# A change to a kernel

A Trainium2 kernel in raw Bass. Each change is traced through the code before it is run; then its result is given, and at the end why.

## The inputs

From the reference program:

~~~python
D_MODEL = 1024
BATCH = 1
SEQ = 512
DEPTH = 1
DEC_BATCH = 8
DEC_SEQ = 4
PAST_LEN = 4096
PAGE_SIZE = 128
CHUNK = 128
D_A = D_MODEL
H_A = 4
DH_A = D_A // H_A
D_RNN = D_MODEL
H_B = 8
BLK_B = D_RNN // H_B
CONV_W = 4
LRU_C = 8.0
N_GROUPS = 4
E_PER_GROUP = 8
N_EXPERTS = N_GROUPS * E_PER_GROUP
D_EXPERT = 256
TOP_K_INNER = 2
EPS = 1e-6
D_IN = 2 * D_A + D_RNN + 2 * D_MODEL
SPLITS = (D_A, 2 * D_A, 2 * D_A + D_RNN, 2 * D_A + D_RNN + D_MODEL)
kernel_name = 'hybrid_gmlp_rglru_hmoe_step'
_drawn_inputs = setup_inputs
def setup_inputs(seed: int = 0) -> dict:
    key = jax.random.key(seed)
    ks = jax.random.split(key, 32)
    f32 = jnp.float32
    nrm = lambda k, shape, scale: jax.random.normal(k, shape, f32) * scale
    a_c = jax.random.uniform(ks[10], (DEPTH, D_RNN), f32, 0.9, 0.999)
    a0 = a_c ** (1.0 / LRU_C)
    return {
        'x_prompt': nrm(ks[0], (BATCH, SEQ, D_MODEL), 1.0),
        'x_sample': nrm(ks[1], (DEC_BATCH, DEC_SEQ, D_MODEL), 1.0),
        'state_lru_h': nrm(ks[2], (DEPTH, DEC_BATCH, D_RNN), 0.5),
        'state_conv': nrm(ks[3], (DEPTH, DEC_BATCH, CONV_W - 1, D_RNN), 1.0),
        'norm1': 1.0 + nrm(ks[4], (DEPTH, D_MODEL), 0.05),
        'w_in': nrm(ks[5], (DEPTH, D_MODEL, D_IN), D_MODEL ** -0.5),
        'ln_g': 1.0 + nrm(ks[6], (DEPTH, D_A), 0.05),
        'ln_b': nrm(ks[7], (DEPTH, D_A), 0.05),
        'w_s': nrm(ks[8], (DEPTH, H_A, CHUNK, CHUNK), CHUNK ** -0.5),
        'b_s': 1.0 + nrm(ks[9], (DEPTH, H_A, CHUNK), 0.1),
        'conv_w': nrm(ks[11], (DEPTH, CONV_W, D_RNN), CONV_W ** -0.5),
        'conv_b': nrm(ks[12], (DEPTH, D_RNN), 0.02),
        'lru_lambda': jnp.log(a0) - jnp.log1p(-a0),
        'w_rg_a': nrm(ks[13], (DEPTH, H_B, BLK_B, BLK_B), BLK_B ** -0.5),
        'b_rg_a': nrm(ks[14], (DEPTH, H_B, BLK_B), 0.02),
        'w_rg_x': nrm(ks[15], (DEPTH, H_B, BLK_B, BLK_B), BLK_B ** -0.5),
        'b_rg_x': nrm(ks[16], (DEPTH, H_B, BLK_B), 0.02),
        'w_out': nrm(ks[17], (DEPTH, D_MODEL, D_MODEL), D_MODEL ** -0.5),
        'norm2': 1.0 + nrm(ks[18], (DEPTH, D_MODEL), 0.05),
        'w_route_group': nrm(ks[19], (DEPTH, D_MODEL, N_GROUPS), D_MODEL ** -0.5),
        'b_route_group': nrm(ks[20], (DEPTH, N_GROUPS), 0.01),
        'w_route_expert': nrm(ks[21], (DEPTH, D_MODEL, N_EXPERTS), D_MODEL ** -0.5),
        'b_route_expert': nrm(ks[22], (DEPTH, N_EXPERTS), 0.01),
        'w_gate': nrm(ks[23], (DEPTH, N_EXPERTS, D_MODEL, D_EXPERT), D_MODEL ** -0.5),
        'w_up': nrm(ks[24], (DEPTH, N_EXPERTS, D_MODEL, D_EXPERT), D_MODEL ** -0.5),
        'w_down': nrm(ks[25], (DEPTH, N_EXPERTS, D_EXPERT, D_MODEL), D_EXPERT ** -0.5),
        'norm_f': 1.0 + nrm(ks[26], (D_MODEL,), 0.05),
    }
def setup_inputs(seed=0):
    import zlib
    import numpy as np
    out = dict(_drawn_inputs(seed))
    spreads = {}
    factors = {'b_rg_a': 5.34, 'b_rg_x': 5.368, 'b_route_group': 8.0, 'b_route_expert': 3.867}
    for name, (base, spread) in spreads.items():
        noise = np.random.default_rng([zlib.crc32(name.encode()), seed]).standard_normal(out[name].shape)
        drawn = base * np.exp(spread * noise) if base else spread * noise
        out[name] = __import__('jax').numpy.asarray(drawn.astype(out[name].dtype))
    for name, factor in factors.items():
        out[name] = (out[name] * factor).astype(out[name].dtype)
    return out
~~~

## The kernel

This version passes the check below. Parts that the changes do not touch are left out, as marked.

~~~python
from contextlib import ExitStack
import concourse.bass as bass
from concourse import mybir
P = 128
D = 1024
KT = D // P
SEQ = 512
NT = SEQ // P
DB, DS = 8, 4
S = DB * DS
TA = SEQ + S
TILES = NT + 1
# ... lines 13 to 15 left out
NE = NG * EG
NL = NG + NE
FE = 256
CAP = 64
PAIRS = NE // 2
MAXCHUNK = -(-TA // CAP)
EXTRA = 2 * TA // CAP
HEAD = 12
TAIL = PAIRS - HEAD
XC_ = EXTRA + TAIL
# ... lines 26 to 37 left out
READ = (1, 0, 2, NT - 1)
# ... lines 39 to 43 left out
FIRST = 1
KEPT = HEAD - 1
GATED = 6
SWAP = range(7, PAIRS - 1)
N_EXTRA, N_ORDER = 1, 1 + EXTRA
N_NEED, N_COUNT, N_KEPT = N_ORDER + PAIRS, N_ORDER + PAIRS + 1, N_ORDER + PAIRS + 2
# ... lines 50 to 78 left out
def build(nc, x, wmix, wgate, chan, wst, bs, rows, wr, br, wmoe, y, vp, vs, st):
# ... lines 80 to 83 left out
    K = 1024
    BASE = -(-nc.sbuf_base // 64) * 64
    GU = KT * 512
    EW = GU + 2 * D
    wslot = [[at(f"wslot{q}{s}", (first + s * 24) * K, [P, EW]) for s in range(2)]
# ... lines 89 to 118 left out
    colh = at("colh", R_T + 2560, [P, 2, TILES, PAIRS], BF16)
    toks = at("toks", R_T + 2880, [P, 2, 2, TILES, 2, PAIRS], BF16)
    pick = at("pick", R_T + 4160, [P, 2, TILES, NE])
    rsk = at("rsk", R_T + 5440, [P, 3, 2, TILES, PAIRS], BF16)
# ... lines 123 to 127 left out
    R_E = R_W + 16 * K
    xg = at("xg", R_E, [P, D])
    xgT = at("xgT", R_E + 4 * K, [P, KT, P])
    yo = at("yo", R_E + 8 * K, [P, D])
    hs = at("hs", R_E + 12 * K, [P, FE])
    hm = at("hm", R_E + 13 * K, [P, FE])
    hT = at("hT", R_E + 14 * K, [P, 2, P])
# ... lines 135 to 145 left out
    ident = small("ident", [P, P])
    ones = small("ones", [P, P], F32)
# ... lines 148 to 215 left out
    rt = small("rt", [P, PAIRS])
    rtx = small("rtx", [P, XC_])
    idx = small("idx", [P, 2, PAIRS], U32)
# ... lines 219 to 222 left out
    warm = small("warm", [P, 1])
# ... lines 224 to 229 left out
    with ExitStack() as ctx:
        ps = ctx.enter_context(nc.psum_tensor("ps", [P, 8, 512], F32))
# ... lines 232 to 237 left out
        part_in = [[[sem(f"part{n}_in{q}{s}") for s in range(2)] for q in range(3)] for n in range(3)]
        ahead_in = sem("ahead_in")
        last_in = [sem("last_in0"), sem("last_in1")]
        last_gu_in = [sem("last_gu_in0"), sem("last_gu_in1")]
# ... lines 242 to 247 left out
        y_out = sem("y_out")
# ... lines 249 to 254 left out
        held = sem("held")
# ... lines 256 to 327 left out
        xgT_sb = sem("xgT_sb")
# ... lines 329 to 331 left out
        gu_mm = sem("gu_mm")
        silu_done = sem("silu_done")
        hm_ready = sem("hm_ready")
        hT_mm = sem("hT_mm")
        hT_sb = sem("hT_sb")
        pair_mm = sem("pair_mm")
        yo_sb = sem("yo_sb")
# ... lines 339 to 366 left out
        PARTS = ((0, GU // 2), (GU // 2, GU), (GU, EW))
        LAST_GU = ((GU // 2, 3 * GU // 4), (3 * GU // 4, GU))
        LAST_DOWN = ((GU, GU + D), (GU + D, EW))
# ... lines 370 to 372 left out
        PE_TILE, PE_BANK = NT - 1, 0
        LGB, TABB, TOTB, WARMB = (3, 3, 3, 3, 1), 0, 5, 2
        HT_BANK = (3, 2)
# ... lines 376 to 384 left out
        def _(sp_):
# ... lines 386 to 413 left out
            def expert_part(q, s, n, part):
                lo, hi = PARTS[part]
                e.dma_start(wslot[q][s][:, lo:hi], wmoe[n][:, lo:hi]).then_inc(part_in[part][q][s], 16)
            def next_units(j):
                for p in range(4):
                    e.wait_ge(lo_ready, j * 4 + (8 + p + 1))
                    e.sem_inc(held, 1)
                    e.wait_ge(sproj, j + 1)
                    e.sem_inc(held, 1)
                    e.dma_start(raw[:, p, :, :], wmix[bass.ds(j * 4 + (12 + p), 1)].rearrange("a p k c -> (a p) k c")).then_inc(raw_in[p], 16)
# ... lines 424 to 477 left out
            e.dma_start(at0[:], wmoe[0][:, GU // 2:GU].rearrange("p (n c) -> p n c", n=4)).then_inc(part_in[1][0][0], 16)
# ... lines 479 to 481 left out
            def refill_part(q, count, number, part):
                lo, hi = PARTS[part]
                e.wait_ge((gu_half, gu_mm, pair_mm)[part], count)
                e.sem_inc(held, 1)
                for s in range(2):
                    e.dma_start(wslot[q][s][:, lo:hi], wmoe[bass.ds(number + s, 1), :, lo:hi].rearrange(
                        "a p c -> (a p) c")).then_inc(part_in[part][q][s], 16)
# ... lines 489 to 491 left out
            for n in range(3):
                e.wait_ge(gu_first, n + 1)
                for s in range(2):
                    e.dma_start(wslot[0][s][:, n * 512:n * 512 + 512], wmoe[12 + s][:, n * 512:n * 512 + 512]).then_inc(first_in, 16)
            e.wait_ge(gu_half, 1)
            for s in range(2):
                e.dma_start(wslot[0][s][:, 1536:2048], wmoe[12 + s][:, 1536:2048]).then_inc(part_in[0][0][s], 16)
            e.wait_ge(gu_mm, 1)
            e.dma_start(wslot[0][1][:, GU // 2:GU], wmoe[7][:, GU // 2:GU]).then_inc(part_in[1][0][1], 16)
# ... lines 501 to 506 left out
            nx = e.value_load(nxi[0:1, 0:1], min_val=0, max_val=EXTRA)
# ... lines 508 to 511 left out
            def further(count, m):
                refill(2, count, e.value_load(nxi[0:1, bass.ds(m + N_EXTRA, 1)], min_val=0, max_val=NE - 2))
            need = e.value_load(nxi[0:1, N_NEED:N_NEED + 1], min_val=0, max_val=1)
            with e.If(need > 0):
                further(HEAD, 0)
            with e.If(nx > 1):
                with e.Fori(1, nx) as m:
                    further(m + HEAD, m)
            refill(2, nx + HEAD, order(14))
            def last_half(lo, hi, signals):
                for s in range(2):
                    e.dma_start(wslot[0][s][:, lo:hi], wmoe[NE - 2 + s][:, lo:hi]).then_inc(signals[s], 16)
            e.wait_ge(gu_half, nx + (HEAD + 1))
            e.sem_inc(held, 1)
            last_half(*PARTS[0], part_in[0][0])
            e.wait_ge(gu_mm, nx + (HEAD + 1))
            e.sem_inc(held, 1)
            last_half(*LAST_GU[0], part_in[1][0])
            last_half(*LAST_GU[1], last_gu_in)
            e.wait_ge(pair_mm, nx + (HEAD + 1))
            e.sem_inc(held, 1)
            last_half(*LAST_DOWN[0], part_in[2][0])
            last_half(*LAST_DOWN[1], last_in)
            e.wait_ge(pair_mm, nx + (PAIRS - 2))
            e.sem_inc(held, 1)
# ... lines 537 to 540 left out
            e.wait_ge(y_out, nx * 16 + 16 * PAIRS)
            e.sem_inc(held, 1)
# ... lines 543 to 553 left out
        def _(g):
            own = Steps(g, pool_s)
            g.memset(bdiag[:], 0.0).then_inc(masks, 1)
            own.then(g.memset(ident[:], 0.0))
            g.affine_select(out=ident[:], in_=ident[:], compare_op=ALU.not_equal, fill=1.0, base=0,
# ... lines 559 to 566 left out
            g.memset(ones[:], 1.0).then_inc(masks, 1)
# ... lines 568 to 584 left out
            with g.Fori(1, KT) as j:
                g.wait_ge(gates_mm, FIRST + j)
                g.dma_start(gw[:], wgate[bass.ds(j, 1)].rearrange("a p w c -> (a p) w c")).then_inc(gw_in, 16)
            g.wait_ge(unit_done, STEPS)
            def gather_at(offsets):
                g.indirect_dma_start(
                    out=xg[:, :], out_offset=None, in_=xnd,
                    in_offset=bass.IndirectOffsetOnAxis(ap=offsets, axis=0),
                    bounds_check=TA - 1, oob_is_err=False).then_inc(xg_in, 16)
            def gather(table, column, count):
                g.tensor_copy(colg[:], table[:, 0, column]).then_inc(colg_copied, 1)
                g.wait_ge(colg_copied, count)
                g.sem_inc(held, 1)
                gather_at(colg[:, 0:1])
            def scatter_at(offsets):
                g.indirect_dma_start(
                    out=ytok, out_offset=bass.IndirectOffsetOnAxis(ap=offsets, axis=0),
                    in_=yo[:, :], in_offset=None, bounds_check=2 * TA - 1, oob_is_err=False).then_inc(y_out, 16)
            def scatter(table, column, count):
                g.wait_ge(yo_sb, FIRST + count)
                g.sem_inc(held, 1)
                g.tensor_copy(coly[:], table[:, 1, column]).then_inc(coly_copied, 1)
                g.wait_ge(coly_copied, count)
                g.sem_inc(held, 1)
# ... lines 609 to 614 left out
            scatter_at(idx[:, 1, PAIRS - 1:PAIRS])
            g.wait_ge(xgT_mm, FIRST + 1)
            gather(idx, slice(1, 2), 1)
            def rows_of_passes(a, b):
                with g.Fori(a, b) as G:
                    g.wait_ge(xgT_mm, FIRST + G + 2)
                    g.sem_inc(held, 1)
                    gather(idx, bass.ds(G + 2, 1), G + 2)
                    scatter(idx, bass.ds(G, 1), G + 1)
            rows_of_passes(0, SWAP[0] - 2)
            g.wait_ge(swapped, 1)
            rows_of_passes(SWAP[0] - 2, HEAD - 2)
            g.wait_ge(extra_ready, 1)
            nx = g.value_load(nxi[0:1, 0:1], min_val=0, max_val=EXTRA)
            for n in (HEAD - 2, HEAD - 1):
                g.wait_ge(xgT_mm, FIRST + n + 2)
                gather(idxx, slice(n + 2 - HEAD, n + 3 - HEAD), n + 2)
                scatter(idx, slice(n, n + 1), n + 1)
            with g.Fori(0, nx + (TAIL - 2)) as m:
                g.wait_ge(xgT_mm, FIRST + m + (HEAD + 2))
                g.sem_inc(held, 1)
                gather(idxx, bass.ds(m + 2, 1), m + (HEAD + 2))
                scatter(idxx, bass.ds(m, 1), m + (HEAD + 1))
            g.wait_ge(yo_sb, FIRST + nx + (PAIRS - 1))
            g.sem_inc(held, 1)
            scatter_at(idx[:, 1, PAIRS - 2:PAIRS - 1])
        @block.scalar
        def _(a):
            own = Steps(a, act_s)
            for first_one in (sproj_sb, xr_ev, u_ev, ga_ev, gates_ev, yo_sb, hT_sb):
                a.sem_inc(first_one, FIRST)
            def split_hi(n, slot, hslot, count):
                a.wait_ge(raw_in[slot], count)
                a.activation(WH[hslot], raw[:, slot, :, :].rearrange("p k c -> p (k c)"),
                             ACT.Copy).then_inc(hi_ready, 1)
            def v_hi(n):
# ... lines 651 to 653 left out
                a.activation(VH[n % 4], raw[:, n % RAW, :, :].rearrange("p k c -> p (k c)"),
                             ACT.Copy).then_inc(hi_ready, 1)
            a.wait_ge(ss_ready, 1)
            own.then(a.activation(rstd[:], ss[:], ACT.Sqrt))
            def x_hi(t):
                for b in range(2):
                    a.wait_ge(xT_ready, 2 * t + b + 1)
                    a.activation(xh[:, 4 * b:4 * b + 4, t * P:(t + 1) * P],
                                 ps[:, TB[2 * t + b], :].rearrange("p (k c) -> p k c", k=4), ACT.Copy).then_inc(xh_ready, 1)
# ... lines 663 to 666 left out
            def x_root(t):
                r = rowsof(t)
                a.wait_ge(sq_ready, 2 * t + 1)
                a.activation(rstd[0:r, t:t + 1], ss[0:r, t:t + 1], ACT.Sqrt, scale=1.0 / D, bias=eps[0:r, :]).then_inc(sq_ready, 1)
# ... lines 671 to 689 left out
            a.activation(t8[:, 1, :], t8[:, 0, :], ACT.Exp, scale=-1.0).then_inc(ex_out, 1)
            def v_rows_out(half, tiles):
                c = slice(half * 512, half * 512 + 512)
# ... lines 693 to 698 left out
            a.activation(sp[:], ps[:, v_banks(0)[1], :], ACT.Copy).then_inc(vsum, 1)
# ... lines 700 to 707 left out
            a.activation(sp[:], ps[:, v_banks(1)[1], :], ACT.Copy).then_inc(vsum, 1)
# ... lines 709 to 713 left out
            with a.Fori(0, KT) as j:
# ... lines 715 to 719 left out
                a.activation(sp[:], ps[:, 6, :], ACT.Copy).then_inc(sproj_sb, 1)
# ... lines 721 to 723 left out
                a.activation(XR[:, 3:3 + SEQ], ps[:, 0, :], ACT.Copy).then_inc(xr_ev, 1)
                a.wait_ge(sproj_T, FIRST + j + 1)
                a.activation(sq[:].rearrange("p u s -> p (u s)"), ps[:, 7, 0:4 * S], ACT.Copy).then_inc(sq_sb, 1)
                a.wait_ge(sq_sb, j + 1)
                a.activation(XR[:, 3 + SEQ:XRW].rearrange("p (b s) -> p b s", b=DB)[:, :, 3:7],
                             sq[:, 0, :].rearrange("p (b s) -> p b s", b=DB), ACT.Copy).then_inc(xr_ev, 1)
# ... lines 730 to 732 left out
                a.activation(U[:, 0:SEQ], ps[:, 1, :], ACT.Copy).then_inc(u_ev, 1)
                a.activation(smp(U), sq[:, 1, :], ACT.Copy).then_inc(u_ev, 1)
# ... lines 735 to 739 left out
                a.activation(GA[:, 0:SEQ], ps[:, 2, :], ACT.Tanh, scale=0.5).then_inc(ga_ev, 1)
                a.activation(smp(GA), sq[:, 2, :], ACT.Tanh, scale=0.5).then_inc(ga_ev, 1)
                a.wait_ge(u_poly, j + 1)
                a.activation(U1[:], U1[:], ACT.Tanh, scale=GELU_K).then_inc(u_tanh, 1)
                a.wait_ge(gates_mm, FIRST + j + 1)
                for w, T in ((0, TR), (1, TI)):
                    b = hb[:, bass.ds(j, 1), w]
                    a.activation(T[:, 0:SEQ], ps[:, 4 + w, :], ACT.Tanh, scale=0.5, bias=b).then_inc(gates_ev, 1)
                    a.activation(smp(T), ps[:, 7, (4 + w) * S:(5 + w) * S], ACT.Tanh, scale=0.5, bias=b).then_inc(gates_ev, 1)
                cp, cn = csp[:, bass.ds(j, 1), 0], csp[:, bass.ds(j, 1), 1]
                a.wait_ge(gates_ev, FIRST + j * 4 + 4)
                a.activation(A[:], TR[:], ACT.Exp, scale=cp, bias=cp).then_inc(a_ready, 1)
                a.activation(TR[:], TR[:], ACT.Tanh, scale=cn, bias=cn).then_inc(a_ready, 1)
# ... lines 753 to 756 left out
                a.activation(ps[:, 3, :], ps[:, 3, :], ACT.Tanh, scale=0.5).then_inc(gb_ev, 1)
                a.activation(gbs[:], sq[:, 3, :], ACT.Tanh, scale=0.5).then_inc(gb_ev, 1)
# ... lines 759 to 767 left out
            def xT2_copy(count, k):
                a.wait_ge(xT2_mm, count)
                a.activation(xn2T[:, k:k + 2, :], ps[:, 6, :].rearrange("p (k c) -> p k c", k=2), ACT.Copy).then_inc(xT2_sb[0], 1)
            def by_tokens(count, bank, lo, hi):
                a.wait_ge(lgT_mm, count)
                a.activation(sp[:, lo:hi], ps[:, bank, lo:hi], ACT.Copy).then_inc(lgT_sb, 1)
            for m in range(2 * UNITS_O):
# ... lines 775 to 780 left out
                if m in (5, 8):
                    if m == 8:
                        a.wait_ge(vfold, 3)
                    a.activation(sp[:], ps[:, O_ROWS[m // 8], :], ACT.Copy).then_inc(vsum, 1)
# ... lines 785 to 809 left out
            a.activation(xn2T[:, 4:KT, 0:P], ps[:, 6, :].rearrange("p (k c) -> p k c", k=4), ACT.Copy).then_inc(xT2_sb[0], 1)
# ... lines 811 to 814 left out
            for cleared in (xg, yo):
                a.activation(cleared[:], x1[:, 0, :], ACT.Copy, scale=0.0).then_inc(zeroed, 1)
# ... lines 817 to 820 left out
            def expert_pass(G, scale):
                a.activation(warm[:], ones[:, 0:1], ACT.Silu)
                a.wait_ge(gu_mm, G + 1)
                a.activation(hs[:], ps[:, 2, 0:FE], ACT.Silu, scale=scale).then_inc(silu_done, 1)
                for f in range(2):
                    a.wait_ge(hT_mm, G * 2 + (f + 1))
                    a.activation(hT[:, f, :], ps[:, HT_BANK[f], 0:P], ACT.Copy).then_inc(hT_sb, 1)
                a.wait_ge(pair_mm, G + 1)
                a.wait_ge(y_out, G * 16 + 16)
                a.activation(yo[:], ps[:, 6:8, :].rearrange("p b c -> p (b c)"), ACT.Copy).then_inc(yo_sb, 1)
            a.wait_ge(rt_ready, 1)
            expert_pass(0, rt[:, 0:1])
            with a.Fori(1, SWAP[0]) as G:
                expert_pass(G, rt[:, bass.ds(G, 1)])
            a.wait_ge(swapped, 1)
            with a.Fori(SWAP[0], HEAD) as G:
                expert_pass(G, rt[:, bass.ds(G, 1)])
            a.wait_ge(nx_ready, 1)
            a.wait_ge(extra_ready, 2)
            nx = a.value_load(nxi[0:1, 0:1], min_val=0, max_val=EXTRA)
            with a.Fori(0, nx + (TAIL - 1)) as m:
                expert_pass(m + HEAD, rtx[:, bass.ds(m, 1)])
            a.wait_ge(gate_rows_mm, 2)
# ... lines 844 to 850 stand in the diff
                r = rowsof(t)
                if t == NT:
                    a.wait_ge(sample_mm, 1)
                    rows_ = ps[0:S, SAMPLE_BANK:SAMPLE_BANK + 2, :].rearrange("p b c -> p (b c)")
                elif t == PE_TILE:
                    a.wait_ge(tile_mm, 1)
                    rows_ = ps[:, PE_BANK:PE_BANK + 2, :].rearrange("p b c -> p (b c)")
                else:
                    a.wait_ge(added[t], 1)
                    rows_ = x1[:, t, :]
                a.wait_ge(n2_sq, 2 * TILES + n)
                a.activation(junk3[0:r, :], rows_, ACT.Square, accum_out=ss[0:r, t:t + 1]).then_inc(n2_sq, 1)
                a.wait_ge(n2_sq, 2 * TILES + n + 1)
                a.activation(rstd[0:r, t:t + 1], ss[0:r, t:t + 1], ACT.Sqrt, scale=1.0 / D, bias=eps[0:r, :]).then_inc(fin_sq, 1)
        @block.vector
        def _(d):
            own = Steps(d, dve_s)
            for first_one in (conv_done, ya_done, merged, xgT_sb, hm_ready):
                d.sem_inc(first_one, FIRST)
# ... lines 870 to 879 left out
            def x_lo(t):
                for b in range(2):
                    d.wait_ge(xh_ready, 2 * t + b + 1)
                    part = slice(4 * b, 4 * b + 4), slice(t * P, t * P + P)
# ... lines 884 to 927 left out
            def router_constants():
                d.wait_ge(masks, 8)
                own.then(d.tensor_tensor_scan(iota[:], ones[:], ones[:], 0.0, ALU.mult, ALU.add))
                own.then(d.tensor_scalar(iota[:], iota[:], -1.0, None, ALU.add))
                d.tensor_scalar(caps[:], iota[:, 1:MAXCHUNK], float(CAP), None, ALU.mult)
# ... lines 933 to 939 left out
                own.then(d.tensor_scalar(slots[:, CAP:P], slots[:, CAP:P], ODD - CAP, None, ALU.add))
# ... lines 941 to 946 left out
                d.tensor_tensor(halves2[:], ident[:, 0:NL], ident[:, CAP:CAP + NL], ALU.add)
                own.then(d.memset(mcnt[:], 0.0))
                d.tensor_copy(onesb[:], ones[:])
# ... lines 950 to 985 left out
            def convolution(j):
                col = lambda c, n=1: ch[:, bass.ds(j, 1), c:c + n].rearrange("p a c -> p (a c)")
# ... lines 988 to 1000 left out
                sj = so[:, bass.ds(j, 1), :].rearrange("p a c -> p (a c)")
                d.tensor_copy(sj[:, 9:12], XR[:, SEQ:SEQ + 3])
                d.tensor_copy(sj[:, 12:36].rearrange("p (b s) -> p b s", b=DB), xrs[:, :, 4:7]).then_inc(conv_done, 1)
            def channel(j, last):
                col = lambda c, n=1: ch[:, bass.ds(j, 1), c:c + n].rearrange("p a c -> p (a c)")
                sj = so[:, bass.ds(j, 1), :].rearrange("p a c -> p (a c)")
# ... lines 1007 to 1013 left out
                d.tensor_tensor(U1[:], U1[:], zT[:, bass.ds(j, 1), :].rearrange("p a t -> p (a t)"), ALU.mult).then_inc(u_free, 1)
# ... lines 1015 to 1041 left out
                mh, ml = [mhl[:, :, n, bass.ds(j, 1), :].rearrange("p g a t -> p g (a t)") for n in range(2)]
                rows_ = M[:, 0:SEQ].rearrange("p (g t) -> p g t", g=2)
                own.then(d.tensor_copy(mh, rows_))
                own.then(d.tensor_copy(ms[:, bass.ds(j, 1), :].rearrange("p a t -> p (a t)"), M[:, SEQ:TA]))
# ... lines 1046 to 1081 left out
            def add_rows(half, p, bank):
                t = TILE_AT[p]
                c = slice(half * 512, half * 512 + 512)
# ... lines 1085 to 1118 left out
            def route_count(a, b):
# ... lines 1120 to 1131 left out
                d.sem_inc(cnt_in, 1)
            def route_columns(a, b):
                pairs = ohe[:, :, a:b, :].rearrange("p s t (e h) -> p s t e h", h=2)
                own.then(d.tensor_tensor(colh[:, :, a:b, :], pairs[:, :, :, :, 0], pairs[:, :, :, :, 1], ALU.add))
                for part in range(2):
                    for y_ in range(2):
                        d.tensor_tensor(toks[:, part, :, a:b, y_, :], colh[:, :, a:b, :],
                                        bc2(tokc[:, part, y_, :, a:b], PAIRS), ALU.mult).then_inc(pos_ready, 1)
# ... lines 1140 to 1144 left out
            def rstd_columns(a, b):
                for part in range(3):
                    d.tensor_tensor(rsk[:, part, :, a:b, :], colh[:, :, a:b, :],
                                    rsp[:, part, a:b].rearrange("p (s t c) -> p s t c", s=1, c=1).broadcast_to([P, 2, b - a, PAIRS]),
# ... lines 1149 to 1236 left out
            d.tensor_scalar(idx[:].rearrange("p y c -> p (y c)"), ps[:, TABB, 0:2 * PAIRS], -1.0, NOWHERE,
# ... lines 1238 to 1241 left out
            d.tensor_copy(rt[:], ps[:, 4, 0:PAIRS]).then_inc(rt_ready, 1)
# ... lines 1243 to 1249 left out
            for s in range(2):
                d.tensor_scalar(dgs[:, s, :], ident[0:S, 0:S], gate[0:S, s, POS[NT]:POS[NT] + 1], None, ALU.mult).then_inc(dgs_ready, 1)
            nck = MAXCHUNK - 1
            def extra_counts():
                d.wait_ge(total_mm, 1)
                per = ps[:, TOTB, 0:NE].rearrange("p (e h) -> p e h", h=2)
                most, n, upto, above = xcnt[:, 0, 0:PAIRS], xcnt[:, 1, 0:PAIRS], xcnt[:, 0, PAIRS:NE], xcnt[:, 1, PAIRS:NE]
                one = lambda k: word[0:1, k:k + 1]
                word = c8[0:1, PAIRS:NE, :].rearrange("p e c -> p (e c)")
                own.then(d.reduce_max(most, per, axis=AX))
                own.then(d.tensor_tensor(c8[:, 0:PAIRS, :], bc(most, nck), row(caps[:], PAIRS), ALU.is_gt))
                own.then(d.reduce_sum(n, c8[:, 0:PAIRS, :], axis=AX))
                own.then(d.tensor_tensor_scan(upto, ones[:, 0:PAIRS], n, 0.0, ALU.mult, ALU.add))
# ... lines 1263 to 1265 left out
                own.then(d.tensor_tensor(key17[0:1, :, 0:PAIRS], xcnt[0:1, 0:1, 0:PAIRS].broadcast_to([1, EXTRA, PAIRS]),
                                         iota[0:1, 0:EXTRA].rearrange("p (m a) -> p m a", a=1).broadcast_to([1, EXTRA, PAIRS]), ALU.is_gt))
                own.then(d.reduce_sum(cnt17[0:1, :], key17[0:1, :, 0:PAIRS], axis=AX))
# ... lines 1269 to 1275 left out
                d.tensor_scalar(nxi[0:1, N_COUNT:N_COUNT + 1], one(1), -16.0, 16.0 * (HEAD // 3 + 1), ALU.mult, ALU.add)
# ... lines 1277 to 1281 left out
                moved, at_kept = word[0:1, 64:64 + PAIRS], word[0:1, 80:80 + PAIRS]
                d.tensor_scalar(moved, iota[0:1, 0:PAIRS], one(4), one(3), ALU.is_equal, ALU.mult)
                own.then(d.tensor_scalar(at_kept, iota[0:1, 0:PAIRS], float(KEPT), one(2), ALU.is_equal, ALU.mult))
                own.then(d.tensor_tensor(moved, moved, at_kept, ALU.add))
                own.then(d.tensor_tensor(moved, moved, iota[0:1, 0:PAIRS], ALU.add))
                d.tensor_scalar(nxi[0:1, N_ORDER:N_ORDER + PAIRS], moved, 2.0, None, ALU.mult).then_inc(nx_ready, 1)
            def extra_slots():
# ... lines 1289 to 1298 left out
                own.then(d.scalar_tensor_tensor(out=posx[:], in0=chk[:], scalar=-float(CAP), in1=rkf, op0=ALU.mult, op1=ALU.add))
# ... lines 1300 to 1313 left out
            def rows_bank(b):
                k = slice(b * 4, b * 4 + 4)
                return d.tensor_tensor(xgT[:, k, :], ps[:, b, :].rearrange("p (k c) -> p k c", c=P),
                                       ch[:, k, C_G2:C_G2 + 1].broadcast_to([P, 4, P]), ALU.mult)
            def rows_T(G):
                d.wait_ge(xgT_half, G + 1)
                rows_bank(0).then_inc(rows_half, 1)
                d.wait_ge(xgT_mm, FIRST + G + 1)
                rows_bank(1).then_inc(xgT_sb, 1)
            def swap_columns():
# ... lines 1324 to 1327 left out
                d.tensor_copy(idx[:, :, KEPT:KEPT + 1], idx[:, :, bass.ds(kept, 1)])
                own.then(d.tensor_copy(rt[:, KEPT:KEPT + 1], rt[:, bass.ds(kept, 1)]))
                d.tensor_copy(idx[:, :, bass.ds(kept, 1)], turn[:, 0:2].rearrange("p (y a) -> p y a", a=1))
                own.then(d.tensor_copy(rt[:, bass.ds(kept, 1)], turn[:, 2:3]))
                d.sem_inc(swapped, 1)
            def extra_columns():
                d.wait_ge(tabx_mm, 1)
                own.then(d.tensor_copy(rtx[:, 0:EXTRA], ps[:, 4, 2 * EXTRA:3 * EXTRA]))
# ... lines 1336 to 1338 left out
                nx = d.value_load(nxi[0:1, 0:1], min_val=0, max_val=EXTRA)
                d.tensor_copy(idxx[:, :, bass.ds(nx, TAIL)], idx[:, :, HEAD:PAIRS]).then_inc(extra_ready, 1)
                d.tensor_copy(rtx[:, bass.ds(nx, TAIL)], rt[:, HEAD:PAIRS]).then_inc(extra_ready, 1)
                d.wait_ge(extra_ready, 2)
                return nx
            def gated(G, scale):
                d.wait_ge(silu_done, G + 1)
                for f in range(2):
                    c = slice(f * P, f * P + P)
                    d.scalar_tensor_tensor(out=hm[:, c], in0=ps[:, 2, FE + f * P:FE + f * P + P], scalar=scale, in1=hs[:, c],
                                           op0=ALU.mult, op1=ALU.mult).then_inc(hm_ready, 1)
            rows_T(0)
            gated(0, rt[:, 0:1])
            rows_T(1)
            extra_counts()
            gated(1, rt[:, 1:2])
            rows_T(2)
            extra_slots()
            gated(2, rt[:, 2:3])
            rows_T(3)
            swap_columns()
            nx = extra_columns()
            def last_gates():
# ... lines 1362 to 1364 left out
                for s in range(2):
                    d.tensor_scalar(dgt[:, s, :], ident[:], gate[:, s, POS[PE_TILE]:POS[PE_TILE] + 1], None, ALU.mult)
                d.tensor_copy(stk[0:S, :], dgs[:, 0, :])
                d.tensor_copy(stk[2 * S:3 * S, :], ident[2 * S:3 * S, 2 * S:3 * S])
                own.then(d.tensor_copy(slot_at[:, 0:1], idx[:, 1, PAIRS - 1:PAIRS]))
                own.then(d.tensor_scalar(slot_at[:, 1:2], slot_at[:, 0:1], -float(TA), None, ALU.add))
                d.wait_ge(gate_rows_mm, 1)
                for s, out in ((0, wlast), (1, wtmp)):
                    d.scalar_tensor_tensor(out=out[:, 0:SEQ], in0=tok_at[:, 0:SEQ], scalar=slot_at[:, s:s + 1],
                                           in1=ps[:, 4 + s, :], op0=ALU.is_equal, op1=ALU.mult)
                    i = d.scalar_tensor_tensor(out=out[:, SEQ:TA], in0=tok_at[:, SEQ:TA], scalar=slot_at[:, s:s + 1],
                                               in1=ps[:, 3, (8 + s) * S:(9 + s) * S], op0=ALU.is_equal, op1=ALU.mult)
                own.then(i)
                d.tensor_tensor(wlast[:], wlast[:], wtmp[:], ALU.add).then_inc(wlast_ready, 1)
            with d.Fori(3, GATED) as G:
                gated(G, rt[:, bass.ds(G, 1)])
                rows_T(G + 1)
            last_gates()
            with d.Fori(GATED, HEAD) as G:
                gated(G, rt[:, bass.ds(G, 1)])
                rows_T(G + 1)
# ... lines 1386 to 1392 stand in the diff
                d.wait_ge(back_in[t][s], 16)
                return d.scalar_tensor_tensor(out=x1[:, t, :], in0=gy[:, s, t, :], scalar=gate[:, s, POS[t]:POS[t] + 1],
                                              in1=rows_, op0=ALU.mult, op1=ALU.add)
            def combine(t):
                own.then(slot(0, t, x1[:, t, :]))
                own.then(slot(1, t, x1[:, t, :]))
            def add_last(t, count):
                d.wait_ge(last_mm, count)
                d.tensor_tensor(x1[:, t, :], last_sums(t), x1[:, t, :], ALU.add).then_inc(added[t], 1)
            def final(t, rows_):
                r = rowsof(t)
                d.wait_ge(fin_sq, LENGTHS.index(t) + 1)
                own.then(d.reciprocal(rstd[0:r, t:t + 1], rstd[0:r, t:t + 1]))
                d.scalar_tensor_tensor(out=yf[0:r, t, :], in0=rows_, scalar=rstd[0:r, t:t + 1], in1=nf[0:r, :],
                                       op0=ALU.mult, op1=ALU.mult).then_inc(fin_ready, 1)
            d.wait_ge(const_in, NCONST)
            combine(1)
            d.wait_ge(last_mm, 1)
# ... lines 1411 to 1418 left out
            final(PE_TILE, ps[:, PE_BANK:PE_BANK + 2, :].rearrange("p b c -> p (b c)"))
            final(NT, ps[0:S, SAMPLE_BANK:SAMPLE_BANK + 2, :].rearrange("p b c -> p (b c)"))
        @block.tensor
        def _(pe):
            for first_one in (sproj_T, gates_mm, xgT_mm):
                pe.sem_inc(first_one, FIRST)
# ... lines 1425 to 1431 left out
            def sample_rows(slots_, u, sbank, sts):
                for q in range(4):
                    k = 2 * u - 2 + q
                    from_ = raw[:, slots_[q // 2], :, :].rearrange("p k c -> p (k c)")
                    i = pe.matmul(ps[S * q:S * q + S, sbank, :], sts[:, k, :], from_[:, q % 2 * 512:q % 2 * 512 + 512],
                                  start=k < 4, stop=k >= 4, tile_position=(0, S * q), skip_group_check=True)
                i.then_inc(rows_mm, 1)
            def v_tile(half, u, t):
                n = half * 4 + u
                for kk in range(2):
                    k = 2 * u + kk
                    c = slice(kk * 512, kk * 512 + 512)
                    tok = slice(t * P, t * P + P)
# ... lines 1445 to 1450 left out
            def xT(t):
                pe.wait_ge(xn_ready, t + 1)
                if t == NT:
                    for k in range(KT):
                        i = pe.transpose(ps[:, 3, k * S:(k + 1) * S], xt[0:S, NT, k * P:(k + 1) * P], ident[0:S, 0:S])
                    i.then_inc(xT_ready, 1)
                    return
                for b in range(2):
                    if 2 * t + b >= 3:
                        pe.wait_ge(xl_ready, 2 * t + b - 2)
                    for k in range(4):
                        i = pe.transpose(ps[:, TB[2 * t + b], k * P:(k + 1) * P],
                                         xt[:, t, (4 * b + k) * P:(4 * b + k + 1) * P], ident[:])
# ... lines 1464 to 1470 left out
            keep_warm(4, WARMB, ident)
            xT(0)
            keep_warm(2, WARMB, ident)
# ... lines 1474 to 1501 left out
            pe.matmul(ps[:, 7, :], ones[:], wsT[:].rearrange("p h t -> p (h t)"), start=True, stop=True).then_inc(rs_mm, 1)
# ... lines 1503 to 1545 left out
            def channel_tile(j, z_here):
# ... lines 1547 to 1551 left out
                for k in range(KT):
                    q = k % 4
                    i = pe.matmul(ps[S * q:S * q + S, 6, :].rearrange("p (u c) -> p u c", u=4), xs[:, k, :], raw[:, :, k, :],
                                  start=k < 4, stop=k >= 4, tile_position=(0, S * q), skip_group_check=True)
# ... lines 1556 to 1559 left out
                for p, freed in enumerate((xr_ev, u_ev, ga_ev, None)):
# ... lines 1561 to 1568 left out
                    for k in range(KT):
                        c = slice(k * P, k * P + P)
# ... lines 1571 to 1593 left out
            def o_unit(n, group, half, u, before):
# ... lines 1595 to 1600 left out
                for i, t in enumerate(((0, 1), (2, 3))[group]):
                    tok = slice(i * P, i * P + P)
                    for kk in range(2):
                        k = 2 * u + kk
                        c = slice(kk * 512, kk * 512 + 512)
# ... lines 1606 to 1624 left out
            def x1T(bank, where):
                for i, (t, k) in enumerate(where):
                    l = pe.transpose(ps[:, bank, i * P:(i + 1) * P], x1[:, t, k * P:(k + 1) * P], ident[:])
                l.then_inc(xT2_mm, 1)
            def logits_T(bank, rows_, lo, hi, ks):
                for k in ks:
                    h = CAP * (k % 2)
                    l = pe.matmul(ps[h:h + NL, bank, lo:hi], wrt[:, k, :], rows_[:, k, :], start=k < 2, stop=k >= KT - 2,
                                  tile_position=(0, h), skip_group_check=True)
                return l
            def logits(p, lo):
                return pe.matmul(lg_at(p), sp[:, lo:lo + rowsof(TILE_AT[p])], halves2[:], start=True, stop=True, skip_group_check=True)
            def rank_terms(bank, a, b, moving, stationary, start, stop):
                return pe.matmul(ps[:, bank, a * NE:b * NE], stationary[:], moving, start=start, stop=stop, skip_group_check=True)
# ... lines 1639 to 1649 left out
            for m in range(UNITS_O, 2 * UNITS_O):
# ... lines 1651 to 1658 left out
                if m == 9:
                    pe.wait_ge(x1_ready, 6)
                    for k in range(KT):
                        l = pe.transpose(ps[:, 4, k * S:(k + 1) * S], x1[0:S, NT, k * P:(k + 1) * P], ident[0:S, 0:S])
# ... lines 1663 to 1697 left out
            keep_warm(5, TOTB, ones)
# ... lines 1699 to 1701 left out
            def table(a, b, s, start, stop):
                for p in range(a, b):
                    r = rowsof(TILE_AT[p])
                    for part in range(2):
                        l = pe.matmul(ps[:, TABB, 0:2 * PAIRS], posh[0:r, s, p, :],
                                      toks[0:r, part, s, p].rearrange("p y c -> p (y c)"),
                                      start=start and p == a and part == 0, stop=stop and p == b - 1 and part == 1,
                                      skip_group_check=True)
# ... lines 1710 to 1714 left out
            keep_warm(1, TOTB, ones)
# ... lines 1716 to 1719 left out
            keep_warm(1, TOTB, ones)
            pe.wait_ge(rsk_ready, 6)
            for s in range(2):
                for p in range(TILES):
                    r = rowsof(TILE_AT[p])
                    for part in range(3):
                        l = pe.matmul(ps[:, 4, 0:PAIRS], posh[0:r, s, p, :], rsk[0:r, part, s, p, :],
# ... lines 1727 to 1731 left out
            keep_warm(2, WARMB, ones)
# ... lines 1733 to 1746 left out
            def transposes(G):
                pe.wait_ge(xg_in, G * 16 + 16)
                pe.wait_ge(xgT_sb, FIRST + G)
                for c in range(KT):
                    l = pe.transpose(ps[:, c // 4, (c % 4) * P:(c % 4 + 1) * P], xg[:, c * P:(c + 1) * P], ident[:])
# ... lines 1752 to 1754 left out
            def tile_half(h, stationary, rows_, start, stop):
                return pe.matmul(ps[:, PE_BANK + h, :], stationary, rows_, start=start, stop=stop, skip_group_check=True)
            def tile_terms(stationary, rows_, stop):
                for h in range(2):
                    l = tile_half(h, stationary, rows_[:, h * 512:h * 512 + 512], False, stop)
                return l
            def sample_terms(stationary, rows_, start, stop):
                for h in range(2):
                    l = pe.matmul(ps[0:S, SAMPLE_BANK + h, :], stationary, rows_[:, h * 512:h * 512 + 512], start=start, stop=stop)
                return l
            def last_terms(t, stationary, rows_, start, stop):
                for h in range(2):
                    l = pe.matmul(ps[:, LAST_BANK[t] + h, :], stationary, rows_[:, h * 512:h * 512 + 512], start=start, stop=stop,
                                  skip_group_check=True)
                return l
            def begin(bank):
                for h in range(2):
                    l = pe.matmul(ps[:, bank + h, :], onesb[:], row(onesb[:], 4), start=True, stop=False, skip_group_check=True)
                l.then_inc(gate_rows_mm, 1)
            def pair(G, q, weights_in, next_rows, half_in=None, first_at=None, first_pass=False):
                halves = range(len(weights_in))
# ... lines 1776 to 1784 stand in the diff
                    if c == 0 and first_at:
                        pe.wait_ge(ahead_in, 48)
# ... lines 1787 to 1795 stand in the diff
                                      at0[:, c - 4, :] if first_pass and c >= 4 and s == 0 else wslot[q][s][:, c * 512:(c + 1) * 512],
                                      start=c == 0, stop=c == KT - 1,
                                      tile_position=(0, CAP * s), skip_group_check=True)
                    if c < 3 and first_pass:
                        l.then_inc(gu_first, 1)
                    if c == 3:
                        l.then_inc(gu_half, 1)
                l.then_inc(gu_mm, 1)
                if next_rows:
                    transposes(G + 1)
                pe.wait_ge(hT_sb, FIRST + G * 2)
                for f in range(2):
                    pe.wait_ge(hm_ready, FIRST + G * 2 + (f + 1))
                    pe.transpose(ps[:, HT_BANK[f], 0:P], hm[:, f * P:(f + 1) * P], ident[:]).then_inc(hT_mm, 1)
                pe.wait_ge(hT_sb, FIRST + G * 2 + 1)
                for s in halves:
                    pe.wait_ge(part_in[2][q][s], weights_in[s])
                pe.wait_ge(yo_sb, FIRST + G)
# ... lines 1814 to 1822 stand in the diff
                            l = pe.matmul(ps[CAP * s:CAP * s + CAP, 6 + h, :], hT[:, f, CAP * s:CAP * s + CAP],
                                          wslot[q][s][:, o:o + 512], start=f == 0, stop=f == 1,
                                          tile_position=(0, CAP * s), skip_group_check=True)
                l.then_inc(pair_mm, 1)
            transposes(0)
            pair(0, 0, (16, 16), True, first_pass=True)
            pair(1, 1, (16, 16), True)
            pair(2, 2, (16, 16), True)
            extra_table()
            pair(3, 0, (32, 32), True, first_at=AHEAD)
            pair(4, 1, (32, 32), True)
            pair(5, 2, (32, 32), True)
            pe.wait_ge(dgs_ready, 2)
            pe.wait_ge(extra_ready, 2)
            for s in range(2):
                for t in range(NT):
                    pe.transpose(ps[:, 4 + s, t * P:(t + 1) * P], gate[:, s, POS[t]:POS[t] + 1].broadcast_to([P, P]), ident[:])
                l = pe.transpose(ps[:, 3, (8 + s) * S:(9 + s) * S], gate[0:S, s, POS[NT]:POS[NT] + 1].broadcast_to([S, P]), ident[0:S, 0:S])
            l.then_inc(gate_rows_mm, 1)
            pe.wait_ge(first_in, 96)
            with pe.Fori(2, HEAD // 3) as i:
                for q in range(3):
                    pair(i * 3 + q, q, (i * 16 + 16,) * 2, True, (i * 16,) * 2 if q == 0 else None)
            pe.wait_ge(wlast_ready, 1)
            begin(LAST_BANK[0])
            pe.wait_ge(nx_ready, 1)
            nx = pe.value_load(nxi[0:1, 0:1], min_val=0, max_val=EXTRA)
            use = 16 * (HEAD // 3 + 1)
            kept_in = pe.value_load(nxi[0:1, N_COUNT:N_COUNT + 1], min_val=use - 16, max_val=use)
            with pe.If(nx > 0):
                with pe.Fori(0, nx) as m:
# ... lines 1854 to 1861 stand in the diff
            pe.wait_ge(yo_sb, FIRST + nx + PAIRS)
            last_rows(0)
            last_rows(1)
            tile_terms(wlast[:, PE_TILE * P:(PE_TILE + 1) * P], yo, False)
            last_rows(2)
            pe.wait_ge(added[1], 1)
            sample_terms(wlast[:, SEQ:TA], yo[:], True, False)
            pe.wait_ge(back_in[PE_TILE][0], 16)
            tile_terms(dgt[:, 0, :], gy[:, 0, PE_TILE, :], False)
            pe.wait_ge(back_in[PE_TILE][1], 16)
            tile_terms(dgt[:, 1, :], gy[:, 1, PE_TILE, :], True).then_inc(tile_mm, 1)
            pe.wait_ge(stk_in, 16)
            pe.wait_ge(sample_in, 48)
            sample_terms(stk[:], gy[0:3 * S, 0, NT, :], False, True).then_inc(sample_mm, 1)
_INS = ["x", "wmix", "wgate", "chan", "wst", "bs", "rows", "wr", "br", "wmoe"]
_OUTS = [("y", (TA, D)), ("vp", (P, D)), ("vs", (S, D)), ("st", (P, KT, OUTC))]
def lay_out(np, i):
    f = lambda n: np.asarray(i[n])
# ... lines 1880 to 1923 left out
~~~

## The check

Each version is built for the chip and then run in the instruction-level simulator with its race detector on. The run must end, and the outputs must be finite and agree with the reference within bounds. A version can fail by a data race, a semaphore race, a deadlock, NaN or inf, wrong values, a read of memory that it has not written, or a refusal by the build. The simulator fills memory that was never written with NaN and refuses most reads of bytes that still belong to an earlier tile. The race detector takes semaphore waits and drains, with what follows from them, as order. Queue order serves between TensorE's matmuls and transposes, except in the row-tile case below; on another engine it does not order a compute instruction's write after an earlier compute instruction's read, whatever the distance. It also counts as data races, when nothing orders them, two engines on one PSUM bank and 32-partition quadrant, reads included; two matmuls from different row tiles of one tiling mode into one bank and quadrant; and two Pool instructions in which different Q7 cores both read or both write the same 16 partitions, the cores being counted from each operand's start partition. A wait on an engine's compute instruction covers its earlier compute instructions. Most reads of SBUF or PSUM bytes last written under another tensor's name are refused, padding included.

## Change 1, to the kernel above

~~~diff
--- before.py
+++ after.py
@@ -844,7 +844,18 @@
             a.activation(ps[:, LAST_BANK[0]:LAST_BANK[0] + 2, :].rearrange("p b c -> p (b c)"), x1[:, 0, :], ACT.Copy).then_inc(own_rows, 1)
             a.wait_ge(gate_rows_mm, 3)
             a.activation(ps[:, PE_BANK:PE_BANK + 2, :].rearrange("p b c -> p (b c)"), x1[:, PE_TILE, :], ACT.Copy).then_inc(own_rows, 1)
-            expert_pass(nx + (PAIRS - 1), rtx[:, bass.ds(nx + (TAIL - 1), 1)])
+            a.activation(warm[:], ones[:, 0:1], ACT.Silu)
+            for f in range(2):
+                c = slice(f * P, f * P + P)
+                a.wait_ge(gu_mm, nx + (PAIRS + f))
+                a.sem_inc(held, 1)
+                a.activation(hs[:, c], ps[:, 2, c], ACT.Silu, scale=rtx[:, bass.ds(nx + (TAIL - 1), 1)]).then_inc(silu_done, 1)
+            for f in range(2):
+                a.wait_ge(hT_mm, nx * 2 + (PAIRS * 2 - 1 + f))
+                a.activation(hT[:, f, :], ps[:, HT_BANK[f], 0:P], ACT.Copy).then_inc(hT_sb, 1)
+            a.wait_ge(pair_mm, nx + PAIRS)
+            a.wait_ge(y_out, nx * 16 + 16 * PAIRS)
+            a.activation(yo[:], ps[:, 6:8, :].rearrange("p b c -> p (b c)"), ACT.Copy).then_inc(yo_sb, 1)
             a.activation(warm[:], ones[:, 0:1], ACT.Sqrt)
             a.dma_start(st, so[:]).then_inc(done_out, 16)
             for n, t in enumerate(LENGTHS):
@@ -1386,7 +1397,11 @@
             with d.Fori(0, nx + (TAIL - 1)) as m:
                 gated(m + HEAD, rtx[:, bass.ds(m, 1)])
                 rows_T(m + (HEAD + 1))
-            gated(nx + (PAIRS - 1), rtx[:, bass.ds(nx + (TAIL - 1), 1)])
+            for f in range(2):
+                c = slice(f * P, f * P + P)
+                d.wait_ge(silu_done, nx + (PAIRS + f))
+                d.scalar_tensor_tensor(out=hm[:, c], in0=ps[:, 2, FE + f * P:FE + f * P + P], scalar=rtx[:, bass.ds(nx + (TAIL - 1), 1)],
+                                       in1=hs[:, c], op0=ALU.mult, op1=ALU.mult).then_inc(hm_ready, 1)
             def last_sums(t):
                 return ps[:, LAST_BANK[t]:LAST_BANK[t] + 2, :].rearrange("p b c -> p (b c)")
             def slot(s, t, rows_):
@@ -1776,9 +1791,6 @@
                 half_in = half_in or weights_in
                 pe.wait_ge(rows_half, G + 1)
                 pe.wait_ge(hm_ready, FIRST + G * 2)
-                if not next_rows:
-                    pe.wait_ge(xgT_sb, FIRST + G + 1)
-                    begin(PE_BANK)
                 for c in range(KT):
                     if c == 4:
                         pe.wait_ge(xgT_sb, FIRST + G + 1)
@@ -1787,9 +1799,6 @@
                     elif c % 4 == 0:
                         for s in halves:
                             pe.wait_ge(part_in[c // 4][q][s], 32 if first_pass and c and s == 0 else (weights_in if c else half_in)[s])
-                    if c == 6 and not next_rows:
-                        for s in halves:
-                            pe.wait_ge(last_gu_in[s], 16)
                     for s in halves:
                         l = pe.matmul(ps[CAP * s:CAP * s + CAP, 2, :], xgT[:, c, CAP * s:CAP * s + CAP],
                                       first_at[s * 4 + c] if first_at and c < 4 else
@@ -1814,9 +1823,6 @@
                 for f in range(2):
                     if f == 1:
                         pe.wait_ge(hT_sb, FIRST + G * 2 + 2)
-                    if f == 1 and not next_rows:
-                        for s in halves:
-                            pe.wait_ge(last_in[s], 16)
                     for h in range(2):
                         for s in halves:
                             o = GU + f * D + h * 512
@@ -1854,8 +1860,53 @@
                     pair(m + HEAD, 2, (m * 16 + kept_in,) * 2, True)
             pair(nx + HEAD, 0, (use, use), True, (use - 16, use - 16))
             pair(nx + (HEAD + 1), 1, (use, use), True)
+            def last_pair(G):
+                def hidden_T(f):
+                    pe.wait_ge(hm_ready, FIRST + G * 2 + (f + 1))
+                    pe.transpose(ps[:, HT_BANK[f], 0:P], hm[:, f * P:(f + 1) * P], ident[:]).then_inc(hT_mm, 1)
+                def down(f, h):
+                    for s in range(2):
+                        o = GU + f * D + h * 512
+                        l = pe.matmul(ps[CAP * s:CAP * s + CAP, 6 + h, :], hT[:, f, CAP * s:CAP * s + CAP],
+                                      wslot[0][s][:, o:o + 512], start=f == 0, stop=f == 1,
+                                      tile_position=(0, CAP * s), skip_group_check=True)
+                    return l
+                pe.wait_ge(hm_ready, FIRST + G * 2)
+                pe.wait_ge(xgT_sb, FIRST + G + 1)
+                pe.wait_ge(hT_sb, FIRST + G * 2)
+                begin(PE_BANK)
+                for f in range(2):
+                    for c in range(KT):
+                        for s in range(2):
+                            if f == 0 and c == 0:
+                                pe.wait_ge(part_in[0][0][s], use)
+                            if f == 0 and c == 4:
+                                pe.wait_ge(part_in[1][0][s], use + 16)
+                            if f == 0 and c == 6:
+                                pe.wait_ge(last_gu_in[s], 16)
+                        if f == 1 and c == 6:
+                            hidden_T(0)
+                        for s in range(2):
+                            o = c * 512
+                            l = pe.matmul(ps[CAP * s:CAP * s + CAP, 2, :].rearrange("p (w c) -> p w c", w=2)[:, :, f * P:f * P + P],
+                                          xgT[:, c, CAP * s:CAP * s + CAP],
+                                          wslot[0][s][:, o:o + 512].rearrange("p (w c) -> p w c", w=2)[:, :, f * P:f * P + P],
+                                          start=c == 0, stop=c == KT - 1, tile_position=(0, CAP * s), skip_group_check=True)
+                    l.then_inc(gu_mm, 1)
+                pe.wait_ge(hT_sb, FIRST + G * 2 + 1)
+                for s in range(2):
+                    pe.wait_ge(part_in[2][0][s], use + 16)
+                pe.wait_ge(yo_sb, FIRST + G)
+                down(0, 0)
+                hidden_T(1)
+                down(0, 1)
+                pe.wait_ge(hT_sb, FIRST + G * 2 + 2)
+                for s in range(2):
+                    pe.wait_ge(last_in[s], 16)
+                down(1, 0)
+                down(1, 1).then_inc(pair_mm, 1)
             pair(nx + (HEAD + 2), 2, (nx * 16 + kept_in,) * 2, True)
-            pair(nx + (HEAD + 3), 0, (use + 16, use + 16), False, (use, use))
+            last_pair(nx + (HEAD + 3))
             def last_rows(t):
                 last_terms(t, wlast[:, t * P:(t + 1) * P], yo, t != 0, True).then_inc(last_mm, 1)
             pe.wait_ge(own_rows, 2)
~~~

### Trace

1. Hunks in the diff's order.
 - Scalar, last pass: the `expert_pass` call is unrolled. Silu becomes two halves, each waiting on `gu_mm` and reading `ps[:, 2, c]` (bank 2) into `hs[:, c]`. `silu_done` now rises twice. The `hT` and `yo` copies keep their shape.
 - Vector, last pass: `gated` becomes two halves, each behind its own `silu_done` count, reading `ps[:, 2, FE + f * P:...]`.
 - `pair`: three `if not next_rows` blocks go, namely `begin(PE_BANK)`, the `last_gu_in` wait and the `last_in` wait.
 - Tensor: new `last_pair(G)` with `hidden_T`, `down` and two passes over `c`, each writing half of the gate and half of the up columns of bank 2. It replaces the last `pair` call.

2. Counts, with `G = nx + HEAD + 3`. NE is 32, since the final pair is `NE - 2 + s` and the experts number 32, so PAIRS is 16. HEAD is 12, and G = nx + 15 = nx + PAIRS - 1.
 `gu_mm` is nx + 15 after the previous pair. The new halves bring it to nx + 16 and nx + 17, and Scalar waits `nx + (PAIRS + f)`, the same two numbers. With nx = 0 they are 16 and 17.
 `silu_done` goes 15, 16, 17, and Vector waits 16 and 17. `hm_ready` still rises twice: 1 + 2G + 1 and 1 + 2G + 2, as `hidden_T` awaits.
 `hT_mm` waits are `nx * 2 + (31 + f)`, which is 2G + 1 + f. `pair_mm` waits nx + 16, and one increment sits on `down(1, 1)`. The counts agree.

3. Can the new order deadlock? Tensor runs half 0 (c = 0..7), then half 1 c = 0..5, then stops in `hidden_T(0)` for `hm_ready` at 2G + 2. That needs Vector's first half, which needs Scalar's first Silu, which needs `gu_mm` at nx + 16, incremented after half 0. No circle there.
 Next, `pe.wait_ge(hT_sb, FIRST + G * 2 + 1)` needs Scalar's `hT` copy for f = 0. Scalar reaches it after its second Silu, whose `gu_mm` value nx + 17 is posted at the end of half 1, ahead of that Tensor wait.
 `hidden_T(1)` needs the second gated half, which needs only the second Silu. The chain ends.

4. Waits that went with the removed blocks. `begin(PE_BANK)` reappears behind `pe.wait_ge(xgT_sb, FIRST + G + 1)`, so Vector has read banks 0 and 1. The `rows_half` wait is not repeated, but `rows_bank(0)` precedes `rows_bank(1)` on Vector and a wait on the later covers the earlier.
 `last_gu_in` is awaited at c = 6 of half 0 and holds for half 1. `last_in` is awaited before `down(1, 0)`, the first reader of `LAST_DOWN[1]`, which begins at GU + D. `part_in[0]` at `use` and `part_in[1]`, `part_in[2]` at `use + 16` match the arguments of the removed call, `(use + 16, use + 16)` with `half_in` `(use, use)`. These close.

5. Columns and flags. The weight block `o:o + 512` viewed as w = 2 by 256 and cut at `f * P` yields gate columns f·128.. and up columns 256 + f·128... The output view of bank 2 makes the same cut, 2 × 128 columns.
 In half 1 the c = 0 matmul has `start`, which by the Trainium skill's PSUM page clears the bank's written bits on its quadrants, not the data. Half 0 has received its last addition by then, so its values stay. The numbers would be right.
 The two `s` matmuls are column tiles (0, 0) and (0, 64), with no row tile difference.

6. `hidden_T(0)` writes bank 3 and `hidden_T(1)` bank 2. Before the former, `hT_sb` at FIRST + 2G was awaited, so the previous f = 0 copy out of bank 3 is over. Before the latter, `hm_ready` at 2G + 3 shows Vector finished with bank 2, and through `silu_done` Scalar as well. Bank 2's last `hT` reader of the previous pair is covered too, since Scalar's later copy is followed by `yo_sb`, but is that awaited before half 0 writes bank 2?
 `hT_sb, FIRST + G * 2` counts 2G copies past FIRST, which is both copies of all G earlier pairs. That includes the copy out of bank 2, and it closes.

7. Who touches bank 2 between the halves? Half 0 ends with `l.then_inc(gu_mm, 1)`. Tensor's next instructions are half 1's matmuls for c = 0..5, into `ps[CAP * s:CAP * s + CAP, 2, :]`. All waits in the loop are under `f == 0`, except the one in `hidden_T(0)` at c = 6, so nothing holds these twelve matmuls.
 Meanwhile `gu_mm` at nx + 16 releases Scalar into `a.activation(hs[:, c], ps[:, 2, c], ACT.Silu, ...)` with c = 0:128, reading all 128 partitions of bank 2. `ps` is `[P, 8, 512]` in fp32, so index 2 is exactly one 2 KiB bank.
 The columns are disjoint: Tensor writes 128:256 and 384:512. Does disjointness help? The Trainium skill's PSUM page says a different address in the same bank and quadrant still collides, and the check counts two engines on one bank and quadrant, reads included.

8. Is there an indirect order? Tensor would have to await `silu_done` or `hm_ready` before half 1's c = 0. Its first such wait is at c = 6, in `hidden_T(0)`. From c = 6 that wait covers Scalar's first read and Vector's first read, but c = 0..5 are before it.
 Vector adds a second pairing: its read of `ps[:, 2, 256:384]` after `silu_done` nx + 16 is also unordered with those matmuls.
 Later, Scalar's second Silu of bank 2 awaits nx + 17, and Vector's first gated read may run beside it. `silu_done` nx + 16 starts Vector, and Scalar does not wait for Vector before its second read. That is two engines reading one bank, counted as well.

9. Weighing. Counts, waits for weights, flags and column views hold, and no deadlock or wrong number follows from them. The fault is that the halves share bank 2 while the first is read: Tensor's half-1 writes for c = 0..5 against Scalar's Silu of half 0 on every quadrant, with no wait between. It does not depend on nx and stands on every schedule, so the race detector is expected to report a PSUM bank conflict.

Verdict before the run: it fails with a data race (chance of passing: 3 in 100).

### Result

The version failed with a data race.

~~~text
PsumBankConflict: PSUM bank conflict (core 0): Activation READ(ps) and the earlier PE WRITE(ps) both use PSUM bank 2, partitions 0-31, and nothing orders them: the earlier instruction is PE instruction #2188 and engine Activation is only synchronized with PE instructions through #2177.
Prior Instruction I-5004 :  PE Matmult out=[dt.float32@ps_set+1152:[[4096, 64], [256, 2], [1, 128]]] in=[dt.float32@wslot00_49_set+2688:[[6144, 128], [256, 2], [1, 128]], dt.float32@xgT_94_set+640:[[1024, 128], [1, 64]]] start_tensor_calc=False stop_tensor_calc=False tile_size=(128, 64) tile_position=(0, 0) 
Current Instruction I-1719 : ACT Activation out=[dt.float32@hs_96_set:[[256, 128], [1, 128]]] in=[dt.float32@ps_set+1024:[[4096, 128], [1, 128]], 0, dt.float32@rtx_172_set:R[Activation_tmp_1717][[21, 128], [1, 1]], 0] func=ActivationFunctionType.Silu  update:S[silu_done]++1
~~~

## Trying a fix

Step 7 found this fault: PE I-5004 is a half-1 matmul of `last_pair` (output at `ps` offset 1152, bank 2 column 128), and Activation I-1719 is the Silu reading column 0 (offset 1024). Step 8's Scalar/Vector pairing on bank 2 must also go. The halves need separate banks.

~~~diff
--- before.py
+++ after.py
@@ -850,8 +850,8 @@
                 a.wait_ge(gu_mm, nx + (PAIRS + f))
                 a.sem_inc(held, 1)
-                a.activation(hs[:, c], ps[:, 2, c], ACT.Silu, scale=rtx[:, bass.ds(nx + (TAIL - 1), 1)]).then_inc(silu_done, 1)
+                a.activation(hs[:, c], ps[:, 2 + f, c], ACT.Silu, scale=rtx[:, bass.ds(nx + (TAIL - 1), 1)]).then_inc(silu_done, 1)
             for f in range(2):
                 a.wait_ge(hT_mm, nx * 2 + (PAIRS * 2 - 1 + f))
-                a.activation(hT[:, f, :], ps[:, HT_BANK[f], 0:P], ACT.Copy).then_inc(hT_sb, 1)
+                a.activation(hT[:, f, :], ps[:, 2 + f, 0:P], ACT.Copy).then_inc(hT_sb, 1)
             a.wait_ge(pair_mm, nx + PAIRS)
             a.wait_ge(y_out, nx * 16 + 16 * PAIRS)
@@ -1401,5 +1401,5 @@
                 c = slice(f * P, f * P + P)
                 d.wait_ge(silu_done, nx + (PAIRS + f))
-                d.scalar_tensor_tensor(out=hm[:, c], in0=ps[:, 2, FE + f * P:FE + f * P + P], scalar=rtx[:, bass.ds(nx + (TAIL - 1), 1)],
+                d.scalar_tensor_tensor(out=hm[:, c], in0=ps[:, 2 + f, FE + f * P:FE + f * P + P], scalar=rtx[:, bass.ds(nx + (TAIL - 1), 1)],
                                        in1=hs[:, c], op0=ALU.mult, op1=ALU.mult).then_inc(hm_ready, 1)
             def last_sums(t):
@@ -1864,5 +1864,5 @@
                 def hidden_T(f):
                     pe.wait_ge(hm_ready, FIRST + G * 2 + (f + 1))
-                    pe.transpose(ps[:, HT_BANK[f], 0:P], hm[:, f * P:(f + 1) * P], ident[:]).then_inc(hT_mm, 1)
+                    pe.transpose(ps[:, 2 + f, 0:P], hm[:, f * P:(f + 1) * P], ident[:]).then_inc(hT_mm, 1)
                 def down(f, h):
                     for s in range(2):
@@ -1889,5 +1889,5 @@
                         for s in range(2):
                             o = c * 512
-                            l = pe.matmul(ps[CAP * s:CAP * s + CAP, 2, :].rearrange("p (w c) -> p w c", w=2)[:, :, f * P:f * P + P],
+                            l = pe.matmul(ps[CAP * s:CAP * s + CAP, 2 + f, :].rearrange("p (w c) -> p w c", w=2)[:, :, f * P:f * P + P],
                                           xgT[:, c, CAP * s:CAP * s + CAP],
                                           wslot[0][s][:, o:o + 512].rearrange("p (w c) -> p w c", w=2)[:, :, f * P:f * P + P],
~~~

Half 0 and its transpose use bank 2, half 1 and its transpose bank 3. Each transpose awaits the gated read of its own bank, and `hidden_T(0)` leaves half 1's open sums alone. Before half 1, `hT_sb` at `FIRST + G * 2` covers earlier copies from bank 3, and `wlast_ready` covers Vector's gate-row reads there. No count changes. The remaining risk is a left-out user of bank 3 or of a changed count, which looks small. Chance of passing: 88 in 100.

The patched version passed the check.

The run confirms that separate banks cure the reported race; the patched version was not run on a chip. No wait or count changed, so the patch adds no order and gives up nothing of the change: half 1's first matmuls still need no wait for half 0's readers. An `hm_ready` wait before half 1 would also mend it, but loses that overlap.

The cause says "Step 8's Scalar/Vector pairing on bank 2 must also go"; those reads were already ordered. Step 8's unordered pair is Vector's first read against half 1's c = 0..5.

## Why change 1 failed

The rule comes from the check and the Trainium skill's PSUM page: two engines may not use one PSUM bank and 32-partition quadrant unordered. An ordinary `pair` posts `gu_mm` once, after all eight chunks, and bank 2 is next written behind `hm_ready`. That protected the original. A chip is open to the same fault when the two accesses overlap in time: that page reports `PSUM_COLLISION` and mostly wrong data for colliding readers. That chip case is not run here.

The trace in hindsight. The forecast of a data race was right, and step 7 decided it.

Step 8 is false in its claim "Vector's first gated read may run beside it". The second Silu awaits `gu_mm` at nx + 17, posted after half 1's c = 7. Before that, `hidden_T(0)` at c = 6 awaited `hm_ready` at 2G + 2, which is Vector's first gated half. So the second Silu is ordered after that read, and no such fault existed.

Step 8's other pairing, Vector's first read against c = 0..5, is real by the code but was not reported. The patched version lacks it, since Vector's first half reads bank 2 while those matmuls write bank 3. The passing run supports the closures in steps 3 and 4 and the weight and output cuts in step 5. It does not test step 5's claim about `start`, since its halves use separate banks.

To carry over. When a matmul group is split so that readers start on the first part, check that the second part writes another PSUM bank or other 32-partition quadrants, or that its first matmul is ordered after those readers; disjoint columns of one bank and quadrant do not separate engines.
